# A change to a kernel

A Trainium2 kernel in Tile for eight cores. Each change is traced through the code before it is run; then its result is given, and at the end why.

## The inputs

From the reference program:

~~~python
D_MODEL = 1024
BATCH = 1
SEQ = 512
DEPTH = 2
N_MIXERS = 2
N_POOL_LAYERS = (DEPTH + 1) // 2
N_SSM_LAYERS = DEPTH // 2
RMS_EPS = 1e-5
POOL_WINDOWS = (2, 4, 8, 16)
N_POOL_GROUPS = len(POOL_WINDOWS)
POOL_GROUP = D_MODEL // N_POOL_GROUPS
SSM_EXPAND = 2
D_INNER = SSM_EXPAND * D_MODEL
HEAD_DIM = 64
N_HEADS = D_INNER // HEAD_DIM
N_GROUPS = 4
HEADS_PER_GROUP = N_HEADS // N_GROUPS
D_STATE = 128
CONV_K = 4
CHUNK = 128
CONV_DIM = D_INNER + 2 * N_GROUPS * D_STATE
IN_PROJ_DIM = D_INNER + CONV_DIM + N_HEADS
D_FF = 4 * D_MODEL
kernel_name = "pool_ssd_interleaved_hybrid"
_drawn_inputs = setup_float32
def setup_float32(seed: int = 0) -> dict:
    key = jax.random.key(0)
    ks = jax.random.split(key, 20)
    f32 = jnp.float32
    nrm = lambda k, shape, scale: jax.random.normal(k, shape, f32) * scale
    x = jax.random.normal(ks[0], (BATCH, SEQ, D_MODEL), f32)
    norm_mix_g = 1.0 + nrm(ks[1], (DEPTH, D_MODEL), 0.05)
    norm_mlp_g = 1.0 + nrm(ks[2], (DEPTH, D_MODEL), 0.05)
    pool_w = nrm(ks[3], (N_POOL_LAYERS, N_POOL_GROUPS, POOL_GROUP, POOL_GROUP), POOL_GROUP ** -0.5)
    pool_b = nrm(ks[4], (N_POOL_LAYERS, D_MODEL), 0.02)
    pool_scale = 0.5 + nrm(ks[5], (N_POOL_LAYERS, D_MODEL), 0.05)
    ssm_w_in = nrm(ks[6], (N_SSM_LAYERS, D_MODEL, IN_PROJ_DIM), D_MODEL ** -0.5)
    ssm_conv_w = nrm(ks[7], (N_SSM_LAYERS, CONV_K, CONV_DIM), CONV_K ** -0.5)
    ssm_conv_b = nrm(ks[8], (N_SSM_LAYERS, CONV_DIM), 0.02)
    dt0 = jnp.exp(jax.random.uniform(ks[9], (N_SSM_LAYERS, N_HEADS), f32)
                  * (math.log(0.1) - math.log(0.001)) + math.log(0.001))
    ssm_dt_bias = dt0 + jnp.log(-jnp.expm1(-dt0))
    ssm_a_log = jnp.log(jax.random.uniform(ks[10], (N_SSM_LAYERS, N_HEADS), f32, 1.0, 16.0))
    ssm_d = 1.0 + nrm(ks[11], (N_SSM_LAYERS, N_HEADS), 0.1)
    ssm_norm_g = 1.0 + nrm(ks[12], (N_SSM_LAYERS, D_INNER), 0.05)
    ssm_w_out = nrm(ks[13], (N_SSM_LAYERS, D_INNER, D_MODEL), D_INNER ** -0.5)
    mlp_w1 = nrm(ks[14], (DEPTH, D_MODEL, D_FF), D_MODEL ** -0.5)
    mlp_w2 = nrm(ks[15], (DEPTH, D_FF, D_MODEL), D_FF ** -0.5)
    final_g = 1.0 + nrm(ks[16], (D_MODEL,), 0.05)
    return {"x": x, "norm_mix_g": norm_mix_g, "norm_mlp_g": norm_mlp_g,
            "pool_w": pool_w, "pool_b": pool_b, "pool_scale": pool_scale,
            "ssm_w_in": ssm_w_in, "ssm_conv_w": ssm_conv_w, "ssm_conv_b": ssm_conv_b,
            "ssm_dt_bias": ssm_dt_bias, "ssm_a_log": ssm_a_log, "ssm_d": ssm_d,
            "ssm_norm_g": ssm_norm_g, "ssm_w_out": ssm_w_out,
            "mlp_w1": mlp_w1, "mlp_w2": mlp_w2, "final_g": final_g}
def setup_float32(seed=0):
    import zlib
    import numpy as np
    out = dict(_drawn_inputs(seed))
    spreads = {}
    factors = {'pool_b': 4.522, 'ssm_conv_b': 3.929}
    for name, (base, spread) in spreads.items():
        noise = np.random.default_rng([zlib.crc32(name.encode()), seed]).standard_normal(out[name].shape)
        drawn = base * np.exp(spread * noise) if base else spread * noise
        out[name] = __import__('jax').numpy.asarray(drawn.astype(out[name].dtype))
    for name, factor in factors.items():
        out[name] = (out[name] * factor).astype(out[name].dtype)
    return out
def setup_inputs():
    return {k: jnp.asarray(v).astype(jnp.bfloat16) for k, v in setup_float32(0).items()}
~~~

## The kernel

This version passes the check below. Parts that the changes do not touch are left out, as marked.

~~~python
import numpy as np
import ml_dtypes
import concourse.bass as bass
import concourse.tile as tile
from concourse import mybir
BF = mybir.dt.bfloat16
F32 = mybir.dt.float32
ACT = mybir.ActivationFunctionType
OP = mybir.AluOpType
GROUPS = [list(range(8))]
ALL = ("core_a", "core_b", "hbm")
EPS = 1e-5
SILU_MIN = -44.0
def input_shard_spec():
    return {
        "norm_mlp_g": (None, ALL),
        "final_g": (ALL,),
        "pool_w": (None, ("core_a", "core_b"), None, "hbm"),
        "pool_b": (None, ALL),
        "pool_scale": (None, ALL),
        "ssm_dt_bias": (None, ALL),
        "ssm_a_log": (None, ALL),
# ... lines 23 to 28 left out
TW = 656
# ... lines 30 to 43 left out
def _sel():
    t = np.zeros((8, 512), np.float32)
    for r in range(8):
        t[r, 128 * (r // 2):128 * (r // 2) + 128] = 1.0
    return t.astype(ml_dtypes.bfloat16)
class Buf:
    def __init__(self, pool, tag, shape, dt, bufs, psum=False):
        self.pool, self.tag, self.shape, self.dt, self.bufs = pool, tag, shape, dt, bufs
        self.users = []
        self.tile = None
        self.psum = psum
    @property
    def t(self):
        if self.tile is None:
            self.tile = self.pool.tile(self.shape, self.dt, name=self.tag, tag=self.tag, bufs=self.bufs)
        return self.tile
class SliceOf:
    def __init__(self, b, i):
        self.b, self.i = b, i
    @property
    def t(self):
        return self.b.t[:, self.i, :]
ORDER = []
class Net:
    def __init__(self, t, sem):
        self.t, self.sem = t, sem
        self.tag = "net"
        self.keys = [self]
class Op:
    __slots__ = ("eng", "dur", "fn", "deps", "succ", "bufs", "t0", "prio", "start", "end", "idx", "lab", "names", "lag")
LAT = {"PE": 200, "ACT": 150, "DVE": 130, "POOL": 950, "GP": 110, "SP": 0}
class Plan:
    def __init__(self):
        self.ops = []
        self.last_w = {}
        self.readers = {}
    def add(self, eng, dur, fn, r=(), w=(), t0=0):
        o = Op()
        o.eng, o.dur, o.fn, o.t0 = eng, dur, fn, t0
        o.idx = len(self.ops)
        o.lag = 0
        o.lab = [k.tag if isinstance(k, (Buf, Net)) else (k[0].tag, k[1]) if isinstance(k[0], Buf) else k for k in w]
        deps, bufs = set(), []
        for k in list(r) + list(w):
            b = k[0] if isinstance(k, tuple) else k
            if isinstance(b, Buf) and b not in bufs:
                bufs.append(b)
                b.users.append(o.idx)
        for k in r:
            if k in self.last_w:
                deps.add(self.last_w[k])
            self.readers.setdefault(k, []).append(o.idx)
        for k in w:
            if k in self.last_w:
                deps.add(self.last_w[k])
            deps.update(self.readers.get(k, ()))
            self.last_w[k] = o.idx
            self.readers[k] = []
        deps.discard(o.idx)
        o.deps, o.bufs = sorted(deps), bufs
        self.ops.append(o)
        return o
    def lat(self, a, b):
        if a.eng == b.eng and a.eng == "PE":
            return 0
        return LAT[a.eng] + a.lag
    def priorities(self):
        for o in self.ops:
            o.succ = []
        for o in self.ops:
            for d in o.deps:
                self.ops[d].succ.append(o.idx)
        for o in reversed(self.ops):
            o.prio = o.dur + max([self.lat(o, self.ops[q]) + self.ops[q].prio for q in o.succ], default=0)
# ... lines 118 to 189 left out
    def schedule(self, trials=60):
# ... lines 191 to 193 left out
        best = None
# ... lines 195 to 200 left out
        self.span, self.startt, self.endt = best
        self.order = sorted(range(len(self.ops)), key=lambda i: (self.startt[i], i))
    def follow(self, order):
        self.priorities()
        rank = {i: -k for k, i in enumerate(order)}
        self.span, self.startt, self.endt = self.simulate(rank, 0, order)
        self.order = order
    def fillers(self, fill, tags, warm0):
        spans = {}
        for i, o in enumerate(self.ops):
            for b in o.bufs:
                if b.tag in tags:
                    s = spans.setdefault(b, [self.startt[i], self.endt[i]])
                    s[0], s[1] = min(s[0], self.startt[i]), max(s[1], self.endt[i])
        after, t, prev = {}, warm0, None
        for i in [i for i in self.order if self.ops[i].eng == "PE"]:
            s = self.startt[i]
            if s - t > 220:
                best = None
                for tag, n in tags.items():
                    live = [e for b, (a, e) in spans.items() if b.tag == tag and a < s and e > s - 1]
                    past = sorted(e + 250 for b, (a, e) in spans.items() if b.tag == tag and a < s and e <= s - 1)
                    if len(live) >= n:
                        continue
                    free = n - len(live)
                    lo = max([t] + past[len(past) - free:len(past) - free + 1]) if len(past) >= free else t
                    if best is None or lo < best[0]:
                        best = (lo, tag)
                if best is not None and s - best[0] > 220:
                    n = int((s - best[0] - 100) / (0.512 if prev is not None else 0.9) / 128)
                    after.setdefault(prev, []).append(lambda n=n, tag=best[1]: fill(tag, n))
            t, prev = max(t, self.endt[i]), i
        return after
    def emit(self, after):
        for f in after.get(None, ()):
            f()
        for i in self.order:
            self.ops[i].fn()
            for f in after.get(i, ()):
                f()
def kernel(tc, ins, outs):
# ... lines 242 to 245 left out
    seltab = nc.inline_tensor(_sel(), name="kseltab")
    pid = nc.partition_id()
    grp = pid // 2
    ds = bass.ds
    mm = nc.tensor.matmul
    act = nc.scalar.activation
    vec = nc.vector
    g = nc.gpsimd
    plan = Plan()
    with tc.sbuf_pool(name="const", bufs=1) as cp, tc.sbuf_pool(name="work", bufs=2) as wp, \
            tc.psum_pool(name="psum", bufs=1) as pp:
        x_sb = [cp.tile([128, 2, 1024], BF, name=f"x{i}") for i in range(2)]
        xr = x[0].rearrange("(i j p) d -> i p j d", i=2, j=2, p=128)
        cst = cp.tile([128, TW], BF, name="cst")
        wpool = cp.tile([128, 2, 128], BF, name="wpool")
        scb = cp.tile([128, 128], BF, name="scb")
        pbr = cp.tile([1, 128], BF, name="pbr")
        v0 = cp.tile([128, 4], BF, name="v0")
        with nc.allow_non_contiguous_dma(reason="small vectors"):
            nc.sync.dma_start(x_sb[0][:, 0, :], xr[0, :, 0, :])
            nc.scalar.dma_start(x_sb[0][:, 1, :], xr[0, :, 1, :])
            nc.scalar.preload_act_table_set("natural_log_exp_and_others")
            nc.sync.dma_start(cst[:, 0:400], tab[ds(pid * 128, 128), 0:400])
            nc.sync.dma_start(v0[:, 0:2], ins["norm_mix_g"][0, ds(grp * 256, 256)].rearrange("(r p) -> p r", p=128))
            nc.sync.dma_start(wpool[:], ins["pool_w"][0, 0].rearrange("(c p) o -> p c o", p=128))
            g.dma_start(v0[:, 2:4], ins["norm_mlp_g"][:, :].rearrange("r p -> p r"))
            g.dma_start(scb[:], ins["pool_scale"][0].partition_broadcast(128))
            g.dma_start(pbr[:], ins["pool_b"][:, :])
        NR = 32
        vr = cp.tile([NR, 128], BF, name="vr")
        vec.memset(vr[:], 0.0)
        hv = cp.tile([128, 3, 4], BF, name="hv")
        selt = cp.tile([8, 512], BF, name="selt")
        w1 = [cp.tile([128, 8, 512], BF, name=f"w1_{l}") for l in range(2)]
        w2 = [cp.tile([128, 4, 1024], BF, name=f"w2_{l}") for l in range(2)]
        win = cp.tile([128, 8, 640], BF, name="win")
        wdt = cp.tile([128, 8, 4], BF, name="wdt")
        wo = cp.tile([128, 2, 1024], BF, name="wo")
        def load_w1(l, ks=range(8)):
            for k in ks:
                nc.sync.dma_start(w1[l][:, k, :], ins["mlp_w1"][l, k * 128:(k + 1) * 128, :])
        def load_w2(l, ns=range(2)):
            for n in ns:
                for k in range(4):
                    nc.sync.dma_start(w2[l][:, k, n * 512:(n + 1) * 512],
                                      ins["mlp_w2"][l, k * 128:(k + 1) * 128, n * 512:(n + 1) * 512])
        load_w1(0, range(7))
        def loads_0(payload):
            vec.tensor_copy(w1[0][0:1, 7, 0:1], payload.t[0:1, 0:1])
            load_w1(0, range(7, 8))
# ... lines 296 to 309 left out
        def load_win(c0, off, w):
            for n in range(4):
                ksl = slice(2 * n, 2 * n + 2)
                nc.sync.dma_start(win[:, ksl, c0:c0 + w], wi[:, ksl, ds(off, w)])
        def load_small():
            p = pool_pid[0]
            gq = p // 2
            bc = gq * 128 + (p % 2) * 512
            g.dma_start(vr[6:7, :], ins["norm_mix_g"][1:2, ds(p * 128, 128)])
            g.dma_start(vr[7:8, :], ins["final_g"][:].unsqueeze(0))
            g.dma_start(vr[8:10, :], ins["ssm_norm_g"][0].rearrange("(r p) -> r p", p=128))
            for c in range(2):
                g.dma_start(vr[10 + 4 * c:14 + 4 * c, :], cw[0, :, ds(p * 256 + 128 * c, 128)])
            g.dma_start(vr[18:22, :], cw[0, :, ds(bc + 2048, 128)])
            g.dma_start(vr[26:28, :], cb[0, ds(p * 256, 256)].rearrange("(r p) -> r p", p=128))
            g.dma_start(vr[28:29, :], cb[0:1, ds(bc + 2048, 128)])
            for i, n in enumerate(("ssm_dt_bias", "ssm_a_log", "ssm_d")):
                g.dma_start(hv[:, i, :], ins[n][0].partition_broadcast(128))
        def loads_2(payload):
            vec.tensor_copy(win[0:1, 0, 384:385], payload.t[0:1, 0:1])
            load_win(384, pid * 256, 256)
            for k in range(2):
                for n in range(2):
                    nc.sync.dma_start(wo[:, k, n * 512:(n + 1) * 512],
                                      ins["ssm_w_out"][0, k * 128:(k + 1) * 128, n * 512:(n + 1) * 512])
        ident = cst[:, 272:400]
        tri = cst[:, 400:528]
        slo = cst[:, 528:656]
        ones = cp.tile([128, 128], BF, name="ones")
        vec.memset(ones[:], 1.0)
        epsc = cp.tile([128, 1], F32, name="epsc")
        vec.memset(epsc[:], EPS)
        onec = cp.tile([128, 1], F32, name="onec")
        vec.memset(onec[:], 1.0)
        uin = cp.tile([128, 3, 515], BF, name="uin")
        vec.memset(uin[:, :, 0:3], 0.0)
        vc0 = cp.tile([128, 4], F32, name="vc0")
        stat = cp.tile([128, 8], F32, name="stat")
        rst = cp.tile([128, 4], F32, name="rst")
        blend = cp.tile([128, 4, 144], BF, name="blend")
        vc = cp.tile([128, NR], F32, name="vc")
        abc = cp.tile([128, 4], F32, name="abc")
        dcol = cp.tile([128, 2], F32, name="dcol")
        dd = cp.tile([128, 2, 128], BF, name="dd")
        diag = cp.tile([128, 12, 128], BF, name="diag")
        wo2 = wo
        def B(tag, shape, dt=BF, bufs=2):
            return Buf(wp, tag, shape, dt, bufs)
        def P(tag, bufs=1, dt=F32):
            return Buf(pp, tag, [128, 512], dt, bufs, True)
        def M():
            return P("mm", 4)
        def pe(n, fn, r, w, t0=0):
            return plan.add("PE", n * 0.512, fn, r, w, t0)
        def dve(n, fn, r, w, speed=1, t0=0, k=1):
            return plan.add("DVE", k * 62 + n / (0.96 * speed), fn, r, w, t0)
        def sca(n, fn, r, w, ptr=0, t0=0, k=1):
            return plan.add("ACT", k * (52 + 93 * ptr) + n * 0.84, fn, r, w, t0)
        def gp(n, fn, r, w):
            return plan.add("GP", 60 + n * 2.05, fn, r, w)
        def f2(ap):
            return ap.rearrange("p a f -> p (a f)")
        AG = "R p f -> S p R f"
        ROW = "R p f -> S (R p) f"
        A2A = "R p S f -> S p R f"
        T_AG, T_ROW = 1460, 60
        blocks = [{}]
        old, spare = [], []
        cc, scope = [None], [None]
        def N(name, shape):
            if len(blocks) == 2 and shape == [128, 8, 256]:
                t = old.pop(0)
            elif len(blocks) == 2 and shape == [128, 8, 128]:
                if not spare:
                    t = old.pop(0)
                    spare.extend(f2(t[:])[:, i * 1024:(i + 1) * 1024].rearrange("p (a f) -> p a f", a=8) for i in range(2))
                    b = Net(spare.pop(0), len(blocks[-1]))
                    blocks[-1][b] = t
                else:
                    b = Net(spare.pop(0), len(blocks[-1]))
                    blocks[-1][b] = None
                return b
            else:
                t = cp.tile(shape, BF, name=f"{name}_{len(blocks)}_{len(blocks[-1])}")
            b = Net(t, len(blocks[-1]))
            blocks[-1][b] = t
            return b
        def halves(b):
            n = b.t.shape[-1] // 2
            b.keys = []
            for i in range(2):
                q = Net(b.t[:, :, i * n:(i + 1) * n], b.sem if i == 0 else len(blocks[-1]))
                if i:
                    blocks[-1][q] = None
                b.keys.append(q)
            return b.keys
        def open_block(q):
            if scope[0] is not None:
                scope[0].__exit__(None, None, None)
            scope[0] = tc.collective(replica_groups=GROUPS, shared_outs=[t[:] for t in blocks[q].values() if t is not None], sems=len(blocks[q]))
            cc[0] = scope[0].__enter__()
        def next_block():
            keys = list(blocks[0])
            old.extend(t for t in blocks[0].values() if t is not None and len(t.shape) == 3)
            blocks.append({})
            plan.add("POOL", 300, lambda: open_block(1), [], keys + ["block"])
        def send(dst, src, pattern, dur, keys):
            def fn():
                kw = {"rearrange": pattern} if pattern.startswith("R p S") else {"repeat": pattern}
                sem = cc[0].sems[dst.sem]
                i0 = cc[0].remote_dma_broadcast_einops(dst.t[:], src.t[:], remote_sem=sem, **kw)
                cc[0].wait_inc(sem, i0, acquire=[dst.t[:]])
            o = plan.add("POOL", dur, fn, keys + ["block"], [dst])
            if dur == T_ROW and len(blocks) == 1:
                o.lag = 600
        def rowsum(sq, srcs, n=256):
            sp = P("sm")
            row = B("row", [1, n])
            pe(n * len(srcs) + 100, lambda: [mm(sp.t[:, 0:n], ones[:], q(), start=i == 0, stop=i == len(srcs) - 1)
                                             for i, q in enumerate(srcs)], sq, [sp])
            sca(n, lambda: act(row.t[:], sp.t[0:1, 0:n], ACT.Copy), [sp], [row])
            return row
        def rstd_bc(trow, power, dt, tag, tr=0):
            sp = P("sm")
            t = B("lnt", [128, 256], F32)
            r = B(tag, [128, 256], dt)
            pe(680, lambda: mm(sp.t[:, 0:256], ones[0:8, :], trow.t[:], start=True, stop=True), [trow], [sp], tr)
            sca(256, lambda: act(t.t[:], sp.t[:, 0:256], ACT.Ln, bias=epsc[:], scale=1.0 / 1024), [sp], [t], 1)
            sca(256, lambda: act(r.t[:], t.t[:], ACT.Exp, scale=power), [t], [r])
            return r
# ... lines 440 to 444 left out
        def share(hf, payload, row):
            ag[hf] = N("ag", [128, 8, 256])
            tiny[hf] = N("trow", [8, 256])
            send(ag[hf], payload, AG, T_AG, [payload])
            send(tiny[hf], row, ROW, T_ROW, [row])
        def square(hh):
            hsq = B("hsq", [128, 256])
            sca(256, lambda: act(hsq.t[:], hh.t[:], ACT.Square), [hh], [hsq])
            return hsq
        def pool_consts():
            dve(4, lambda: vec.tensor_copy(vc0[:], v0[:]), [], ["vc0"], 1, 4200)
            dve(128, lambda: vec.tensor_mul(pbr[:], pbr[:], scb[0:1, :]), [], ["pbr"], 2, 4850)
            dve(256, lambda: vec.tensor_tensor(wpool[:], wpool[:], scb[:].unsqueeze(1).to_broadcast([128, 2, 128]), OP.mult),
                [], ["wpool"], 2, 4800)
        pool_pid, pe_pid, row_sent = [], [], [None]
        def pool_stage(hf):
            ag[hf] = N("ag", [128, 8, 256])
            halves(ag[hf])
            hh, hsq = B(f"h{hf}", [128, 256], F32), B("hsq", [128, 256])
            h[hf] = hh
            for c in range(2):
                pool_tokens(hf, c, hh, hsq)
            row = rowsum([(hsq, 0), (hsq, 1)], [lambda: hsq.t[:]])
            tiny[hf] = N("trow", [8, 256])
            send(tiny[hf], row, ROW, T_ROW, [row])
            row_sent[0] = row
        def chans(jj, ic):
            return x_sb[jj // 2][:, jj % 2, ds(pe_pid[0] // 2 * 256 + ic * 128, 128)]
        def pool_tokens(hf, c, hh, hsq):
            jj = 2 * hf + c
            tx = (2900, 3700, 10800, 13200)[jj]
# ... lines 476 to 483 left out
            def rs_():
                act(lt.t[:], stat[:, jj:jj + 1], ACT.Ln, bias=stat[:, 4 + jj:5 + jj])
                act(rst[:, jj:jj + 1], lt.t[:], ACT.Exp, scale=-0.5)
            sca(180, rs_, [("stat", jj), ("stat", 4 + jj)], [lt, ("rst", jj)], 1, 0, 2)
            def bl():
                if jj == 0:
                    vec.tensor_scalar(blend[:, 0, 0:128], cst[:, 0:128], rst[:, 0:1], None, OP.mult)
                else:
                    vec.tensor_scalar(blend[:, jj, :], cst[:, 128:272], rst[:, jj:jj + 1], None, OP.mult)
# ... lines 493 to 501 left out
                def mixf(ic=ic, mix=mix):
                    mm(mix.t[:, 0:128], chans(jj, ic), blend[:, jj, 0:128], start=True, stop=jj == 0)
                    if jj > 0:
                        mm(mix.t[:, 0:16], chans(jj - 1, ic), blend[:, jj - 1, 128:144], start=False, stop=True)
# ... lines 506 to 513 left out
            def resf():
                mm(pps.t[:, 0:128], x_sb[hf][:, c, ds(pe_pid[0] * 128, 128)], ident, start=True, stop=False)
                mm(pps.t[:, 0:128], pbr[:], ones[0:1, :], start=False, stop=False)
            pe(362, resf, ["pbr", "peid"], [pps], max(tg, tx))
            def poolf():
                for ic in range(2):
                    mm(pps.t[:, 0:128], wpool[:, ic, :], mixT.t[:, ic, :], start=False, stop=ic == 1)
# ... lines 521 to 531 left out
            if jj == 3:
                dve(1, lambda: loads_2(payload), [payload, "loads_1"], ["loads_2"])
        def pre_gain(hf, gcol, key):
            hh = h[hf]
            b = hg[hf] = B(f"hg{hf}", [128, 256], F32)
            dve(256, lambda: vec.tensor_scalar(b.t[:], hh.t[:], gcol, None, OP.mult), [hh, (hh, 0), (hh, 1), key], [b], 1.3)
        def update(hf, t, gcol, key):
            payload = B("payload", [128, 256])
            hgb, ho = hg[hf], h[hf]
            hn = h[hf] = B(f"h{hf}", [128, 256], F32)
            dve(256, lambda: vec.scalar_tensor_tensor(payload.t[:], t.t[:, 0:256], gcol, hgb.t[:], OP.mult, OP.add),
                [t, hgb, key], [payload], 0.8)
            dve(256, lambda: vec.tensor_add(hn.t[:], ho.t[:], t.t[:, 0:256]), [ho, (ho, 0), (ho, 1), t], [hn])
            return payload, square(hn)
        def mlp(l, hf, pieces=((0, 256),)):
# ... lines 547 to 550 left out
            for mp in range(2):
# ... lines 552 to 554 left out
                def upf(m, q, ks, first, last, p=p, mp=mp):
                    o = m * 256 + q * 128
                    for k in ks:
                        c0 = (2 * mp + m) * 128
                        mm(p.t[:, o:o + 128], w1[l][:, k, c0:c0 + 128], a.t[:, k, q * 128:(q + 1) * 128],
                           start=first and k == 0, stop=last and k == 7)
                for i, (ks, tw, q, m) in enumerate(parts):
                    one = len(split) == 1
                    first, last = one or i == 0, one or i == 7
                    more = [] if one or i == 0 else [(p, 0, 0)] if i < 7 else [(p, y, z) for y in range(2) for z in range(2)]
                    pe(128 * len(ks), lambda m=m, q=q, ks=ks, f=upf, first=first, last=last: f(m, q, ks, first, last),
                       [a.keys[q], ("w1", l)] + more, [(p, m, q)], tw)
                pk = [(p, m, q) for m in range(2) for q in range(2)]
                for m0, m1 in (((0, 2),), ((0, 1), (1, 2)))[mp] if late else ():
                    n = 256 * (m1 - m0)
                    r = B("relu", [128, n], BF, 4)
                    sca(n, lambda p=p, m0=m0, m1=m1, r=r: act(r.t[:], p.t[:, m0 * 256:m1 * 256], ACT.Relu), pk, [r])
                    dve(n, lambda r=r, q0=2 * mp + m0, q1=2 * mp + m1: vec.tensor_mul(f2(u.t[:, q0:q1, :]), r.t[:], r.t[:]),
                        [r], [(u, 2 * mp + m) for m in range(m0, m1)], 2)
                for m in () if late else range(2):
                    r = B("relu", [128, 256], BF, 4)
                    dve(256, lambda p=p, m=m, r=r: vec.scalar_tensor_tensor(r.t[:], p.t[:, m * 256:(m + 1) * 256], 0.0, r1.t[:],
                                                                            OP.max, OP.mult), pk + [r1], [r], 0.8)
                    sca(256, lambda r=r, q=2 * mp + m: act(u.t[:, q, :], r.t[:], ACT.Square), [r], [(u, 2 * mp + m)])
            uk = [(u, k) for k in range(4)]
            res = []
            for t0, n in pieces:
                src = B("rss" if n == 256 else "rsq", [128, 8, n])
                per = 512 // n
                def part(p, off, c, ks, t0=t0, n=n):
                    for k in ks:
                        mm(p.t[:, off:off + n], w2[l][:, k, c * 128:(c + 1) * 128], u.t[:, k, t0:t0 + n],
                           start=k == 0, stop=k == 3)
                for cp_ in range(8 // per):
                    p = M()
                    cs = range(per * cp_, per * cp_ + per)
                    if cp_ == 0 and n == 256:
                        p2 = M()
                        pe(1536, lambda p=p, p2=p2: [part(p, 0, 0, range(3)), part(p2, 0, 1, range(3))], uk[:3] + [("w2", l)], [p, p2],
                           12400 if l == 0 and hf == 0 else 0)
                        pe(512, lambda p=p, p2=p2: [part(p, 0, 0, [3]), part(p2, 0, 1, [3])], uk[3:], [p, p2])
                        for i, q in enumerate((p, p2)):
                            sca(256, lambda q=q, i=i, src=src: act(src.t[:, i, :], q.t[:, 0:256], ACT.Copy), [q], [(src, i)])
                        continue
                    for c in cs:
                        pe(4 * n, lambda p=p, c=c, part=part, n=n, per=per: part(p, c % per * n, c, range(4)), uk + [("w2", l)], [(p, c % per)],
                           (12400 if c < 4 else 14800) if l == 0 and hf == 0 else 0)
                    pk = [(p, i) for i in range(per)]
                    o = lambda src=src, cs=cs: f2(src.t[:, cs[0]:cs[-1] + 1, :])
                    if n < 256 and cp_ % 2 == 0:
                        dve(512, lambda p=p, o=o: vec.tensor_copy(o(), p.t[:]), pk, [(src, c) for c in cs])
                    else:
                        sca(512, lambda p=p, o=o: act(o(), p.t[:], ACT.Copy), pk, [(src, c) for c in cs])
                dst = N("rsd", [128, 8, 256]) if n == 256 else N("rsq", [128, 8, n])
                send(dst, src, A2A, T_AG * n // 256, [(src, i) for i in range(8)])
                if l == 1 and hf == 1:
                    t = P("tp" if t0 == 0 else "y")
                    def red(t=t, dst=dst, n=n):
                        for k in range(8):
                            mm(t.t[:, 0:n], ident, dst.t[:, k, :], start=k == 0, stop=k == 7)
                    pe(8 * n, red, [dst], [t])
                    res.append(t)
                    continue
                s4, s2, s1 = B("s4", [128, 4, n]), B("s2", [128, 2, n]), B("s1", [128, n])
                dve(4 * n, lambda dst=dst, s4=s4: vec.tensor_add(s4.t[:], dst.t[:, 0:4, :], dst.t[:, 4:8, :]), [dst], [s4], 2)
                dve(2 * n, lambda s2=s2, s4=s4: vec.tensor_add(s2.t[:], s4.t[:, 0:2, :], s4.t[:, 2:4, :]), [s4], [s2], 2)
                dve(n, lambda s1=s1, s2=s2: vec.tensor_add(s1.t[:], s2.t[:, 0, :], s2.t[:, 1, :]), [s2], [s1], 2)
                t = B("st", [128, n])
                dve(n, lambda t=t, s1=s1: vec.tensor_mul(t.t[:], s1.t[:], r1.t[:]), [s1, r1], [t], 2)
                res.append(t)
            return res
        def ssm_consts():
            vps = P("tb", 1, BF)
            pe(64, lambda: nc.tensor.transpose(vps.t[:, 0:NR], vr[:], ident[0:NR, 0:NR]), [], [vps], 21000)
            dve(32, lambda: vec.tensor_copy(vc[:], vps.t[:, 0:NR]), [vps], ["vc"])
            sca(4, lambda: act(abc[:], hv[:, 1, :], ACT.Exp), [], ["abc"], 0, 21000)
            dve(4, lambda: vec.tensor_scalar(abc[:], abc[:], -1.0, None, OP.mult), [], ["abc"])
            def dcs():
                for j in range(2):
                    vec.tensor_copy(dcol[0:64, j:j + 1], hv[0:64, 2, 2 * j:2 * j + 1])
                    vec.tensor_copy(dcol[64:128, j:j + 1], hv[64:128, 2, 2 * j + 1:2 * j + 2])
            dve(4, dcs, [], ["dcol"], 1, 21000, 4)
            dve(256, lambda: [vec.tensor_scalar(dd[:, j, :], ident, dcol[:, j:j + 1], None, OP.mult) for j in range(2)],
                ["dcol"], ["dd"], 1.3, 0, 2)
            for q in range(6):
                dve(256, lambda q=q: [vec.tensor_scalar(diag[:, i, :], ident, vc[:, 10 + i:11 + i], None, OP.mult)
                                      for i in (2 * q, 2 * q + 1)], ["vc"], [("diag", q // 2)], 1.3, 0, 2)
            for k in range(2):
                dve(1024, lambda k=k: vec.tensor_scalar(wo2[:, k, :], wo[:, k, :], vc[:, 8 + k:9 + k], None, OP.mult),
                    ["vc"], [("wo2", k)], 3, 30500)
        def ssm_in(hf):
            d = {}
            a, tr = ag[hf], tiny[hf]
            r1 = rstd_bc(tr, -0.5, F32, "r1")
            dp = M()
            def dtf():
                for j in range(2):
                    for k in range(8):
                        mm(dp.t[:, 4 * j:4 * j + 4], a.t[:, k, j * 128:(j + 1) * 128], wdt[:, k, :], start=k == 0, stop=k == 7)
            def dtr_():
                for j in range(2):
                    mm(dp.t[:, 8 + j:9 + j], tr.t[:, j * 128:(j + 1) * 128], ones[0:8, 0:1], start=True, stop=True)
            pe(740, dtf, [a], [(dp, 0)])
            pe(120, dtr_, [tr], [(dp, 1)])
            rc, dtr = B("rc", [128, 2], F32), B("dtr", [128, 2, 4], F32)
            na, dt = B("na", [128, 2, 4], F32), B("dt", [128, 2, 4], F32)
            adt, ec = B("adt", [128, 2, 4]), B("ec", [128, 2, 4])
            def rcf():
                act(rc.t[:], dp.t[:, 8:10], ACT.Ln, bias=epsc[:], scale=1.0 / 1024)
                act(rc.t[:], rc.t[:], ACT.Exp, scale=-0.5)
            sca(180, rcf, [(dp, 1)], [rc], 1, 0, 2)
            dve(140, lambda: [vec.scalar_tensor_tensor(dtr.t[:, j, :], dp.t[:, 4 * j:4 * j + 4], rc.t[:, j:j + 1],
                                                       hv[:, 0, :], OP.mult, OP.add) for j in range(2)],
                [rc, (dp, 0)], [dtr], 1, 0, 2)
            dve(10, lambda: vec.scalar_tensor_tensor(na.t[:], dtr.t[:], -1.0, dtr.t[:], OP.mult, OP.min), [dtr], [na])
            def naf():
                act(na.t[:], na.t[:], ACT.Exp)
                act(na.t[:], na.t[:], ACT.Ln, bias=onec[:])
            sca(220, naf, [], [na], 1, 0, 2)
# ... lines 674 to 682 left out
                def f(i, j):
                    for k in range(8):
                        mm(p.t[:, i * 256:(i + 1) * 256], win[:, k, j * 128:(j + 1) * 128], a.t[:, k, :], start=k == 0, stop=k == 7)
# ... lines 686 to 709 left out
                def convf(q=q, js=js):
                    for i, j in enumerate(js):
                        for k in range(4):
                            mm(q.t[:, i * 256:(i + 1) * 256], diag[:, 4 * j + k, :],
                               uin[:, j, 256 * hf + k:256 * hf + k + 256], start=k == 0, stop=k == 3)
                pe(1024 * m, convf, [("uin", hf, name), ("uin", 0, name)] + [("diag", j) for j in js], [q])
                cv = B("cv", [128, m, 256])
                def cvf(q=q, js=js, cv=cv):
                    for i, j in enumerate(js):
                        act(cv.t[:, i, :], q.t[:, i * 256:(i + 1) * 256], ACT.Identity, bias=vc[:, 26 + j:27 + j])
# ... lines 720 to 731 left out
            def zvf():
                vec.tensor_tensor(zv.t[:], p.t[:].rearrange("p (a f) -> p a f", a=2), rb(), OP.mult)
# ... lines 734 to 746 left out
            def abf():
                for hd in range(4):
                    mm(ab.t[:, hd * 128:(hd + 1) * 128], lh.t[:, hd, :], tri, start=True, stop=True)
# ... lines 750 to 759 left out
            def tbf():
                for j in range(2):
                    nc.tensor.transpose(tb.t[:, j * 128:(j + 1) * 128], xs.t[:, j, cs], ident)
                if not last:
                    nc.tensor.transpose(tb.t[:, 256:384], bc.t[:, 0, cs], ident)
# ... lines 765 to 770 left out
                def ebf():
                    for hd in range(4):
                        mm(eb.t[:, hd * 128:(hd + 1) * 128], ec.t[:, c, hd:hd + 1].to_broadcast([128, 128]), ident,
                           start=True, stop=True)
# ... lines 775 to 777 left out
                def csf():
                    vec.tensor_tensor(csT.t[:], eb4(), bc.t[:, 1, cs].unsqueeze(1).to_broadcast([128, 4, 128]), OP.mult)
                    vec.tensor_copy(cdec.t[:], eb4()[:, :, 127])
# ... lines 781 to 815 left out
        def ssm_out(hf, c, d):
# ... lines 817 to 824 left out
                def f(p=p, cp_=cp_):
                    for o in range(4):
                        for k in range(2):
                            c0 = (4 * cp_ + o) * 128
                            mm(p.t[:, o * 128:(o + 1) * 128], wo2[:, k, c0:c0 + 128], yz.t[:, k, cs], start=k == 0, stop=k == 1)
# ... lines 830 to 839 left out
            def f():
                for q in range(4):
                    mm(p.t[:, q * 128:(q + 1) * 128], selt[:, q * 128:(q + 1) * 128], trow.t[:], start=True, stop=True)
# ... lines 843 to 849 left out
            def m():
                for q in range(4):
                    mm(total.t[:, 0:128], ident, s4.t[:, q, :], start=q == 0, stop=q == 3)
# ... lines 853 to 859 left out
            send(ag[hf].keys[c], payload, AG, T_AG // 2, [payload])
        def final(hf, t0, n, t):
            m = n // 128
            sl = slice(t0, t0 + n)
            fb, hn, hsq = B("payload", [128, n]), B("hfin", [128, n], F32), B("hsq", [128, n])
            hgb, ho = hg[hf], h[hf]
            dve(n, lambda: vec.scalar_tensor_tensor(fb.t[:], t.t[:, 0:n], fin_g, hgb.t[:, sl], OP.mult, OP.add),
                [t, hgb, "vc"], [fb], 0.8)
            dve(n, lambda: vec.tensor_add(hn.t[:], ho.t[:, sl], t.t[:, 0:n]), [ho, (ho, 0), (ho, 1), t], [hn])
            sca(n, lambda: act(hsq.t[:], hn.t[:], ACT.Square), [hn], [hsq])
            sp, tb = P("sm"), P("tb", 1, BF)
            pay, dst = B("fpay", [128, m, 130], BF, 3), N("fdst", [128, m, 8, 130])
            dve(2, lambda: vec.memset(pay.t[:, :, 128:130], 0.0), [], [(pay, 0)])
            pe(50 * m, lambda: [mm(sp.t[:, j:j + 1], hsq.t[:, j * 128:(j + 1) * 128], ones[:, 0:1], start=True, stop=True)
                                for j in range(m)], [hsq], [sp])
            pe(n, lambda: [nc.tensor.transpose(tb.t[:, j * 128:(j + 1) * 128], fb.t[:, j * 128:(j + 1) * 128], ident)
                           for j in range(m)], [fb], [tb])
            sca(2, lambda: act(pay.t[:, :, 128], sp.t[:, 0:m], ACT.Copy), [sp], [(pay, 0)])
            dve(n, lambda: vec.tensor_copy(pay.t[:, :, 0:128], tb.t[:, 0:n].rearrange("p (a f) -> p a f", a=m)),
                [tb], [(pay, 1)], 2)
            send(dst, pay, "R p t f -> S p t R f", T_AG * n // 256, [(pay, 0), (pay, 1)])
            fs = B("fs", [128, m], F32)
            dve(20, lambda: vec.tensor_reduce(fs.t[:], dst.t[:, :, :, 128], mybir.AxisListType.X, OP.add), [dst], [fs])
            def fsf():
                act(fs.t[:], fs.t[:], ACT.Ln, bias=epsc[:], scale=1.0 / 1024)
                act(fs.t[:], fs.t[:], ACT.Exp, scale=-0.5)
            sca(180, fsf, [], [fs], 1, 0, 2)
            for j in range(m):
                o = Net(x_sb[hf][:, t0 // 128 + j, :].rearrange("p (a f) -> p a f", a=8), 0)
                dve(1024, lambda j=j, o=o: vec.tensor_scalar(o.t[:], dst.t[:, j, :, 0:128], fs.t[:, j:j + 1], None, OP.mult),
                    [dst, fs], [o], 3)
                r0 = hf * 256 + t0 + j * 128
                plan.add("SP", 600, lambda o=o, r0=r0: nc.sync.dma_start(out[0, r0:r0 + 128, :], f2(o.t[:])), [o], [("out", hf, r0)])
        mix_g1, fin_g, mlp_g1 = vc[:, 6:7], vc[:, 7:8], vc0[:, 3:4]
        plan.add("PE", 10, lambda: pe_pid.append(nc.tensor.partition_id()), [], ["peid"], 2500)
        pool_consts()
        pool_stage(0)
        plan.add("GP", 1100, lambda: pool_pid.append(g.partition_id()), [row_sent[0]], ["poolid"])
        plan.add("GP", 4800, load_small, [], ["poolid"])
        pool_stage(1)
        ssm_consts()
        d = [None, None]
        for hf in range(2):
            pre_gain(hf, mix_g1, "vc")
            payload, hsq = update(hf, mlp(0, hf)[0], mix_g1, "vc")
            share(hf, payload, rowsum([hsq], [lambda hsq=hsq: hsq.t[:]]))
        for hf in range(2):
            d[hf] = ssm_in(hf)
        next_block()
        def late_loads():
            g.tensor_copy(w1[1][0:8, :, 0:1], tiny_in[1].t[:, 0:8].unsqueeze(2))
            g.tensor_copy(w2[1][0:8, :, 0:1024:512], tiny_in[1].t[:, 0:8].rearrange("p (a b) -> p a b", b=2))
            load_w1(1)
            load_w2(1)
        tiny_in = list(tiny)
        plan.add("SP", 15000, late_loads, [tiny_in[1]], [("w1", 1), ("w2", 1)])
        for hf in range(2):
            pre_gain(hf, mlp_g1, "vc0")
            ag[hf] = N("ag", [128, 8, 256])
            halves(ag[hf])
            d[hf]["h"], h[hf], d[hf]["hsq"] = h[hf], B(f"h{hf}", [128, 256], F32), B("hsq", [128, 256])
            for c in range(2):
                scan(hf, c, d[hf])
                ssm_out(hf, c, d[hf])
            hsq = d[hf]["hsq"]
            row = rowsum([(hsq, 0), (hsq, 1)], [lambda hsq=hsq: hsq.t[:]])
            tiny[hf] = N("trow", [8, 256])
            send(tiny[hf], row, ROW, T_ROW, [row])
        for hf in range(2):
            pre_gain(hf, fin_g, "vc")
            pieces = ((0, 256),) if hf == 0 else ((0, 128), (128, 128))
            for (t0, n), t in zip(pieces, mlp(1, hf, pieces)):
                final(hf, t0, n, t)
        def fill(tag, n):
            p = P(tag, 4 if tag == "mm" else 1)
            for c in range(0, n, 4):
                w = 128 * min(4, n - c)
                mm(p.t[:, 0:w], ones[:], ones[:, 0:1].to_broadcast([128, w]), start=True, stop=True)
        if ORDER:
            plan.follow(ORDER)
        else:
            plan.schedule()
        eng = mybir.EngineType
        with tc.manual_schedule(engines={eng.PE, eng.DVE, eng.Activation, eng.Pool, eng.SP}):
            open_block(0)
            plan.emit(plan.fillers(fill, {"y": 1, "tp": 1, "sm": 1, "mm": 4}, 500))
            scope[0].__exit__(None, None, None)
~~~

## The check

Each version is built for the chip and then run in the instruction-level simulator with its race detector on. The run must end, and the outputs must be finite and agree with the reference within bounds. A version can fail by a data race, a semaphore race, a deadlock, NaN or inf, wrong values, a read of memory that it has not written, or a refusal by the build. The simulator fills memory that was never written with NaN and refuses most reads of bytes that still belong to an earlier tile. Tile gives a tile its slot at its first write; tiles of one tag take their slots in the order in which the code first writes them, while other ready work may be reordered; a deadlock over slots is found when the kernel is built. The race detector takes semaphore waits and drains, with what follows from them, as order. Queue order serves between TensorE's matmuls and transposes, except in the row-tile case below; on another engine it does not order a compute instruction's write after an earlier compute instruction's read, whatever the distance. It also counts as data races, when nothing orders them, two engines on one PSUM bank and 32-partition quadrant, reads included; two matmuls from different row tiles of one tiling mode into one bank and quadrant; and two Pool instructions in which different Q7 cores both read or both write the same 16 partitions, the cores being counted from each operand's start partition. A wait on an engine's compute instruction covers its earlier compute instructions. Most reads of SBUF or PSUM bytes last written under another tensor's name are refused, padding included.

## Change 1, to the kernel above

~~~diff
--- before.py
+++ after.py
@@ -63,7 +63,32 @@
     @property
     def t(self):
         return self.b.t[:, self.i, :]
-ORDER = []
+ORDER = [
+    450, 0, 4, 5, 6, 21, 20, 7, 8, 1, 9, 11, 10, 2, 3, 22, 28, 12, 13, 14, 23, 15, 24, 26, 17, 18, 19, 27, 25, 16,
+    29, 30, 31, 33, 34, 32, 35, 91, 36, 92, 37, 38, 101, 103, 94, 39, 104, 93, 95, 96, 40, 41, 97, 98, 102, 99,
+    105, 106, 107, 42, 108, 100, 88, 109, 48, 43, 111, 44, 110, 46, 89, 112, 113, 47, 45, 55, 90, 54, 118, 49, 56,
+    62, 117, 50, 52, 53, 57, 51, 121, 119, 114, 120, 116, 115, 124, 122, 58, 60, 123, 59, 61, 63, 142, 125, 64,
+    72, 67, 68, 65, 149, 74, 76, 66, 75, 73, 69, 77, 126, 148, 70, 78, 143, 80, 79, 144, 87, 71, 138, 151, 82, 84,
+    145, 83, 81, 150, 146, 127, 139, 152, 147, 154, 153, 140, 128, 156, 155, 141, 129, 130, 163, 132, 164, 131,
+    133, 267, 161, 136, 165, 134, 160, 135, 166, 86, 162, 137, 157, 85, 167, 158, 159, 194, 168, 169, 185, 184,
+    215, 186, 187, 205, 188, 189, 170, 181, 190, 216, 171, 182, 191, 172, 268, 183, 173, 192, 206, 175, 193, 217,
+    301, 176, 340, 177, 269, 218, 178, 174, 309, 219, 180, 207, 179, 270, 195, 302, 220, 196, 303, 223, 197, 208,
+    221, 198, 199, 222, 236, 224, 209, 226, 225, 210, 247, 200, 237, 211, 201, 238, 212, 202, 248, 203, 239, 213,
+    240, 227, 257, 241, 249, 228, 214, 242, 250, 229, 243, 204, 230, 231, 244, 245, 304, 310, 274, 251, 258, 275,
+    305, 277, 278, 252, 232, 271, 306, 307, 253, 259, 312, 254, 246, 233, 272, 234, 308, 235, 279, 341, 255, 260,
+    385, 265, 280, 349, 261, 386, 311, 377, 262, 256, 266, 342, 273, 383, 344, 317, 263, 315, 378, 350, 323, 343,
+    313, 318, 276, 264, 345, 379, 384, 319, 314, 346, 321, 320, 281, 325, 347, 316, 287, 322, 282, 355, 348, 380,
+    283, 324, 288, 327, 353, 351, 352, 381, 328, 326, 382, 354, 285, 284, 357, 329, 289, 356, 363, 358, 286, 359,
+    387, 364, 330, 290, 360, 291, 331, 361, 388, 365, 292, 389, 394, 362, 293, 390, 392, 395, 391, 366, 367, 294,
+    393, 332, 396, 295, 368, 397, 334, 296, 333, 335, 370, 369, 398, 336, 298, 297, 399, 411, 300, 371, 299, 400,
+    401, 337, 372, 338, 402, 339, 373, 403, 374, 376, 375, 405, 404, 406, 412, 462, 407, 463, 413, 527, 414, 516,
+    408, 424, 409, 470, 410, 417, 467, 415, 464, 517, 468, 465, 422, 466, 418, 416, 421, 419, 423, 420, 477, 427,
+    425, 475, 428, 426, 478, 434, 433, 469, 435, 476, 471, 440, 473, 472, 481, 439, 474, 479, 482, 436, 441, 437,
+    480, 429, 438, 430, 499, 502, 431, 500, 501, 432, 485, 503, 442, 513, 484, 496, 497, 495, 494, 486, 498, 483,
+    512, 511, 504, 487, 488, 490, 491, 443, 528, 489, 530, 492, 444, 529, 445, 493, 532, 446, 539, 510, 531, 505,
+    448, 508, 514, 507, 533, 447, 506, 449, 538, 509, 452, 451, 518, 515, 454, 453, 455, 534, 519, 535, 520, 536,
+    541, 521, 537, 540, 522, 543, 542, 456, 544, 457, 460, 523, 458, 461, 524, 545, 459, 525, 546, 526, 547, 548,
+]
 class Net:
     def __init__(self, t, sem):
         self.t, self.sem = t, sem
@@ -227,7 +252,7 @@
                     if best is None or lo < best[0]:
                         best = (lo, tag)
                 if best is not None and s - best[0] > 220:
-                    n = int((s - best[0] - 100) / (0.512 if prev is not None else 0.9) / 128)
+                    n = int((s - best[0] - 100) / (0.512 if s > 8000 else 0.9) / 128)
                     after.setdefault(prev, []).append(lambda n=n, tag=best[1]: fill(tag, n))
             t, prev = max(t, self.endt[i]), i
         return after
@@ -254,6 +279,8 @@
     plan = Plan()
     with tc.sbuf_pool(name="const", bufs=1) as cp, tc.sbuf_pool(name="work", bufs=2) as wp, \
             tc.psum_pool(name="psum", bufs=1) as pp:
+        ones = cp.tile([128, 128], BF, name="ones")
+        vec.memset(ones[:], 1.0)
         x_sb = [cp.tile([128, 2, 1024], BF, name=f"x{i}") for i in range(2)]
         xr = x[0].rearrange("(i j p) d -> i p j d", i=2, j=2, p=128)
         cst = cp.tile([128, TW], BF, name="cst")
@@ -335,8 +362,6 @@
         ident = cst[:, 272:400]
         tri = cst[:, 400:528]
         slo = cst[:, 528:656]
-        ones = cp.tile([128, 128], BF, name="ones")
-        vec.memset(ones[:], 1.0)
         epsc = cp.tile([128, 1], F32, name="epsc")
         vec.memset(epsc[:], EPS)
         onec = cp.tile([128, 1], F32, name="onec")
@@ -348,6 +373,8 @@
         rst = cp.tile([128, 4], F32, name="rst")
         blend = cp.tile([128, 4, 144], BF, name="blend")
         vc = cp.tile([128, NR], F32, name="vc")
+        dg = cp.tile([128, 128], BF, name="dg")
+        last_out = cp.tile([64, 1024], BF, name="last_out")
         abc = cp.tile([128, 4], F32, name="abc")
         dcol = cp.tile([128, 2], F32, name="dcol")
         dd = cp.tile([128, 2, 128], BF, name="dd")
@@ -579,8 +606,8 @@
             uk = [(u, k) for k in range(4)]
             res = []
             for t0, n in pieces:
-                src = B("rss" if n == 256 else "rsq", [128, 8, n])
-                per = 512 // n
+                src = B("rss" if n == 256 else "rsq" if n == 128 else "rse", [128, 8, n])
+                per = min(512 // n, 4)
                 def part(p, off, c, ks, t0=t0, n=n):
                     for k in ks:
                         mm(p.t[:, off:off + n], w2[l][:, k, c * 128:(c + 1) * 128], u.t[:, k, t0:t0 + n],
@@ -602,18 +629,13 @@
                     pk = [(p, i) for i in range(per)]
                     o = lambda src=src, cs=cs: f2(src.t[:, cs[0]:cs[-1] + 1, :])
                     if n < 256 and cp_ % 2 == 0:
-                        dve(512, lambda p=p, o=o: vec.tensor_copy(o(), p.t[:]), pk, [(src, c) for c in cs])
+                        dve(n * per, lambda p=p, o=o, w=n * per: vec.tensor_copy(o(), p.t[:, 0:w]), pk, [(src, c) for c in cs])
                     else:
-                        sca(512, lambda p=p, o=o: act(o(), p.t[:], ACT.Copy), pk, [(src, c) for c in cs])
+                        sca(n * per, lambda p=p, o=o, w=n * per: act(o(), p.t[:, 0:w], ACT.Copy), pk, [(src, c) for c in cs])
                 dst = N("rsd", [128, 8, 256]) if n == 256 else N("rsq", [128, 8, n])
                 send(dst, src, A2A, T_AG * n // 256, [(src, i) for i in range(8)])
                 if l == 1 and hf == 1:
-                    t = P("tp" if t0 == 0 else "y")
-                    def red(t=t, dst=dst, n=n):
-                        for k in range(8):
-                            mm(t.t[:, 0:n], ident, dst.t[:, k, :], start=k == 0, stop=k == 7)
-                    pe(8 * n, red, [dst], [t])
-                    res.append(t)
+                    res.append(dst)
                     continue
                 s4, s2, s1 = B("s4", [128, 4, n]), B("s2", [128, 2, n]), B("s1", [128, n])
                 dve(4 * n, lambda dst=dst, s4=s4: vec.tensor_add(s4.t[:], dst.t[:, 0:4, :], dst.t[:, 4:8, :]), [dst], [s4], 2)
@@ -625,23 +647,24 @@
             return res
         def ssm_consts():
             vps = P("tb", 1, BF)
-            pe(64, lambda: nc.tensor.transpose(vps.t[:, 0:NR], vr[:], ident[0:NR, 0:NR]), [], [vps], 21000)
+            pe(64, lambda: nc.tensor.transpose(vps.t[:, 0:NR], vr[:], ident[0:NR, 0:NR]), [], [vps], 16400)
             dve(32, lambda: vec.tensor_copy(vc[:], vps.t[:, 0:NR]), [vps], ["vc"])
-            sca(4, lambda: act(abc[:], hv[:, 1, :], ACT.Exp), [], ["abc"], 0, 21000)
+            sca(4, lambda: act(abc[:], hv[:, 1, :], ACT.Exp), [], ["abc"], 0, 18600)
             dve(4, lambda: vec.tensor_scalar(abc[:], abc[:], -1.0, None, OP.mult), [], ["abc"])
             def dcs():
                 for j in range(2):
                     vec.tensor_copy(dcol[0:64, j:j + 1], hv[0:64, 2, 2 * j:2 * j + 1])
                     vec.tensor_copy(dcol[64:128, j:j + 1], hv[64:128, 2, 2 * j + 1:2 * j + 2])
-            dve(4, dcs, [], ["dcol"], 1, 21000, 4)
+            dve(4, dcs, [], ["dcol"], 1, 18600, 4)
             dve(256, lambda: [vec.tensor_scalar(dd[:, j, :], ident, dcol[:, j:j + 1], None, OP.mult) for j in range(2)],
                 ["dcol"], ["dd"], 1.3, 0, 2)
             for q in range(6):
                 dve(256, lambda q=q: [vec.tensor_scalar(diag[:, i, :], ident, vc[:, 10 + i:11 + i], None, OP.mult)
                                       for i in (2 * q, 2 * q + 1)], ["vc"], [("diag", q // 2)], 1.3, 0, 2)
+            dve(128, lambda: vec.tensor_scalar(dg[:], ident, fin_g, None, OP.mult), ["vc"], ["dg"], 1.3)
             for k in range(2):
                 dve(1024, lambda k=k: vec.tensor_scalar(wo2[:, k, :], wo[:, k, :], vc[:, 8 + k:9 + k], None, OP.mult),
-                    ["vc"], [("wo2", k)], 3, 30500)
+                    ["vc"], [("wo2", k)], 3, 26500)
         def ssm_in(hf):
             d = {}
             a, tr = ag[hf], tiny[hf]
@@ -890,8 +913,46 @@
                     [dst, fs], [o], 3)
                 r0 = hf * 256 + t0 + j * 128
                 plan.add("SP", 600, lambda o=o, r0=r0: nc.sync.dma_start(out[0, r0:r0 + 128, :], f2(o.t[:])), [o], [("out", hf, r0)])
+        def last_terms(hf):
+            hi, lo = B("hhi", [128, 256], BF, 1), B("hlo", [128, 256], BF, 1)
+            hk = [h[hf], (h[hf], 0), (h[hf], 1)]
+            sca(256, lambda hh=h[hf]: act(hi.t[:], hh.t[:], ACT.Copy), hk, [hi])
+            dve(256, lambda hh=h[hf]: vec.tensor_sub(lo.t[:], hh.t[:], hi.t[:]), hk + [hi], [lo])
+            return hi, lo
+        def final_t(hf, t0, n, dst, hi, lo, i):
+            tags = ((P("tp"), P("y")), (M(), M()), (M(), M()))[i]
+            mats = (lambda: ident, lambda: dg[:])
+            for q in range(2):
+                def early(q=q):
+                    for k, v in enumerate((hi, lo)):
+                        mm(tags[q].t[0:n, 0:128], v.t[:, t0:t0 + n], mats[q](), start=k == 0, stop=False)
+                pe(256, early, [hi, lo, "dg"], [tags[q]])
+            for q in range(2):
+                def red(q=q):
+                    for k in range(8):
+                        mm(tags[q].t[0:n, 0:128], dst.t[:, k, :], mats[q](), start=False, stop=k == 7)
+                pe(1024, red, [dst], [tags[q]])
+            pay, every = B("fpay", [n, 130], BF, 3), N("fdst", [n, 8, 130])
+            scr = B("fsq", [n, 128])
+            sca(128, lambda: act(scr.t[:], tags[0].t[0:n, 0:128], ACT.Square, accum_out=pay.t[:, 128:130].bitcast(F32)),
+                [tags[0]], [scr, (pay, 0)], 1)
+            dve(128, lambda: vec.tensor_copy(pay.t[:, 0:128], tags[1].t[0:n, 0:128]), [tags[1]], [(pay, 1)])
+            send(every, pay, AG, T_AG * n // 256, [(pay, 0), (pay, 1)])
+            fs = B("fs", [n, 1], F32)
+            dve(20, lambda: vec.tensor_reduce(fs.t[:], every.t[:, :, 128:130].bitcast(F32), mybir.AxisListType.XY, OP.add),
+                [every], [fs])
+            def fsf():
+                act(fs.t[:], fs.t[:], ACT.Ln, bias=epsc[0:n, :], scale=1.0 / 1024)
+                act(fs.t[:], fs.t[:], ACT.Exp, scale=-0.5)
+            sca(180, fsf, [], [fs], 1, 0, 2)
+            where = (x_sb[1][:, 0, :], x_sb[1][0:64, 1, :], last_out[:])[i]
+            o = Net(where.rearrange("p (a f) -> p a f", a=8), 0)
+            dve(1024, lambda: vec.tensor_scalar(o.t[:], every.t[:, :, 0:128], fs.t[:, 0:1], None, OP.mult),
+                [every, fs], [o], 3)
+            r0 = hf * 256 + t0
+            plan.add("SP", 600, lambda: nc.sync.dma_start(out[0, r0:r0 + n, :], f2(o.t[:])), [o], [("out", hf, r0)])
         mix_g1, fin_g, mlp_g1 = vc[:, 6:7], vc[:, 7:8], vc0[:, 3:4]
-        plan.add("PE", 10, lambda: pe_pid.append(nc.tensor.partition_id()), [], ["peid"], 2500)
+        plan.add("PE", 10, lambda: pe_pid.append(nc.tensor.partition_id()), [], ["peid"], 1500)
         pool_consts()
         pool_stage(0)
         plan.add("GP", 1100, lambda: pool_pid.append(g.partition_id()), [row_sent[0]], ["poolid"])
@@ -925,11 +986,12 @@
             row = rowsum([(hsq, 0), (hsq, 1)], [lambda hsq=hsq: hsq.t[:]])
             tiny[hf] = N("trow", [8, 256])
             send(tiny[hf], row, ROW, T_ROW, [row])
-        for hf in range(2):
-            pre_gain(hf, fin_g, "vc")
-            pieces = ((0, 256),) if hf == 0 else ((0, 128), (128, 128))
-            for (t0, n), t in zip(pieces, mlp(1, hf, pieces)):
-                final(hf, t0, n, t)
+        pre_gain(0, fin_g, "vc")
+        final(0, 0, 256, mlp(1, 0)[0])
+        hi, lo = last_terms(1)
+        pieces = ((0, 128), (128, 64), (192, 64))
+        for i, ((t0, n), dst) in enumerate(zip(pieces, mlp(1, 1, pieces))):
+            final_t(1, t0, n, dst, hi, lo, i)
         def fill(tag, n):
             p = P(tag, 4 if tag == "mm" else 1)
             for c in range(0, n, 4):
@@ -942,5 +1004,5 @@
         eng = mybir.EngineType
         with tc.manual_schedule(engines={eng.PE, eng.DVE, eng.Activation, eng.Pool, eng.SP}):
             open_block(0)
-            plan.emit(plan.fillers(fill, {"y": 1, "tp": 1, "sm": 1, "mm": 4}, 500))
+            plan.emit(plan.fillers(fill, {"y": 1, "tp": 1, "sm": 1, "mm": 4}, 450))
             scope[0].__exit__(None, None, None)
~~~

### Trace

1. Hunks in diff order.
- `ORDER` becomes a list of 549 op indices (0 to 548), so `plan.follow(ORDER)` replaces `schedule()`.
- Filler size now keys on `s > 8000`; `warm0` is 450.
- `ones` and its memset move to the top.
- `dg` [128,128] and `last_out` [64,1024] are new.
- The `mlp` down part has tag `rse` for n=64, `per = min(512 // n, 4)` and copy widths `n * per`. For l=1, hf=1 it returns `dst` instead of reducing.
- `ssm_consts` has earlier `t0` values and one added op for `dg`.
- `last_terms` and `final_t` are new, using tags `tp`, `y`, `mm`, `fpay`, `fsq`, `fs`, `hhi`, `hlo`.
- `peid` gets `t0` 1500.
- The tail becomes pieces (0,128), (128,64), (192,64), and `pre_gain(1, fin_g)` goes.

2. Does the list cover the plan? Count back from the end. `final_t` adds early×2, red×2, Square, copy, send, reduce, `fsf`, scale and SP, which is 11 ops; three calls are 33, so 516–548. Each down piece has 2×(4+1)+1 = 11 ops, so 483–515. `last_terms` is 462 and 463. `final(0)` has 15 ops, 447–461, so its memset is 447+3 = 450. That op has no inputs and stands first in the list. `mlp(1,0)`'s down part is 429–446. The last number, 548, agrees with the plan's end, so the indices have the right meaning where countable.

3. Does the list put a reader before its writer in the tail? Tile derives order from emission. Piece 0: 485, 484, 486, 483, then copy 487; 488, 490, 491, 489, then 492; then send 493. Piece 1: 499, 502, 500, 501, then 503; 496, 497, 495, 494, then 498; then 504. Piece 2: 513, 512, 511, 510, then 514; 505, 508, 507, 506, then 509; then 515. Reductions: 527 and 528 precede 529 and 530, which follow 504; 516 and 517 precede 518 and 519, which follow 493; 538 and 539 precede 540 and 541. In each call Square and copy (531/532, 520/521, 542/543) precede the sends 533, 522, 544. No inversion here.

4. Can the constants run ahead of their loads? `ssm_consts` reads `vr`, `hv` and `wo` with no key on `load_small` or `loads_2`; only emission order protects these reads. An early transpose would read the zeros from `vec.memset(vr[:], 0.0)`, giving silent wrong values. `wo2` carries `t0` 26500; 85 and 86 stand after 72 to 84 in the list, as such ops should. Counting back puts the transpose at 72, the `vc` copy at 73 and `dg` at 84. In the list 72 comes after `37, 38, 101, 103, 94, 39`; the row send and the two GP ops fall at about 37–39, though `pool_tokens` is partly left out. By that fit `load_small` (39) is emitted well before 72, 74 and 76, and `loads_2`, at or below 68, precedes 85. `dg` (84) follows 73 and precedes every `mats[1]` use.

5. Can four `mm` slots deadlock with 527 holding one early? Walk the first writes.
- 527 takes A; 424, 470 and 417 take the other three. 419 frees 417's tile, and 477 takes that slot.
- 425 and 427 free 424's; 434 takes it, 435 frees it, and 440 takes it.
- 471 and 473 free 470's; 436 takes it. 479 and 481 free 477's, and 441 frees 440's.
- 429 needs two: live are A, 436's tile and these two, four in all. 438 then frees one for 499.
- 431 precedes 485; 503 precedes 513; 496 makes four again, and 498 frees it.
- 487 precedes 488; 528 makes four; 492 frees one.
- 532 precedes 539, and 531 precedes 505. 514 precedes 538.
The live count never passes four, and each release is emitted before the slot is wanted.

6. Are `tp`, `y` and `sm` held in conflict? 516 takes `tp` after 462, which itself needs the finished `h[1]`, so the `tp` tiles of `scan` are already consumed. `sm` runs 412/413, 408/409, 464/465, in turn. Fillers count live spans per tag before choosing one.

7. Does accumulation in the new banks hold? `early` starts with `start=k == 0` for `hi`, then adds `lo`; `red` uses `start=False`, `stop=k == 7`. Each tile owns its bank, so no other start clears its written bits. For n=64 every matmul covers partitions 0–63, the same quadrants. In the down part four columns groups share a bank, but each op completes its k=0..3 before the next, so a later start clears bits of a finished sum only; the Trainium skill's PSUM page says bits, not data, are cleared. The copy reads 0:256, exactly what was written.

8. Is the arithmetic the same? `dst[:, k, :]` as lhsT is [128, n], with `ident` as rhs [128,128], so tags[0] is the token-major sum of h+mlp. With `dg` it is scaled by `fin_g`, which came from bf16 and so stays exact. `hi + lo` carries h to about 16 bits. For l=1, hf=1 the old code also applied no factor after its sum, so the scale is already in u. `out` takes eight 128-wide blocks by R, the channel order.

9. Are the packed statistics legal? `pay.t[:, 128:130].bitcast(F32)` begins at byte 256; in `every` the row pitch is 260 bytes, a multiple of 4, so fp32 starts are aligned. It is written by `accum_out`, moved as bytes, and reduced over XY of [n,8,1] to [n,1]. ScalarE reads tags[0] and VectorE tags[1], separate banks.

10. Networks and space. `rsq` with n=128 uses one of two spares; [128,8,64] and the `fdst` tiles are fresh. Block 1 gains two semaphores. SBUF grows about 10 KiB; the printed weights take some 16+16+10+4 KiB of 208. `fpay` has four tiles on three slots; 543 can reuse one after 533 or 455, both emitted earlier. The `x_sb[1]` outputs and `last_out` are wholly written before their stores. `ones` is still written before the first filler.

11. Weighing. The riskiest access is the keyless constant reads under a frozen order; `39` ahead of `72`, with `loads_2` ahead of 85, closes it as far as the hidden op counts allow. Next is the early hold of an `mm` slot, closed by 438 and 531 preceding 499 and 505. What remains is the unseen op count of `pool_tokens` and `scan`, and the builder's acceptance of the bitcast operands. The forecast is a pass.

Verdict before the run: it passes the check (chance of passing: 80 in 100).

### Result

The version produced NaN or inf.

~~~text
concourse.bass_interp.WorkerFailure: Worker process crashed during simulation: 6 (exit code 1)
Worker 6 raised bass_rust.NonfiniteError: fpay_1811 has 1 nan elements, 0.01201923076923077%
~~~

## Trying a fix

One of 8320 elements is 0.0120192 percent, and 8320 is 64 × 130, so `fpay_1811` is the bf16 payload of a 64-token call of `final_t`. The changed line `accum_out=pay.t[:, 128:130].bitcast(F32)` stores an fp32 sum of squares over columns 128 and 129. `send` then handles `pay` as bf16. An ordinary finite sum has arbitrary low 16 bits. Where bits 14 to 7 are all ones and the seven below are not all zero, column 129 reads as a bf16 NaN, about once in 258 sums; there are 256 sums per core. Step 9 weighed only alignment. As long as `send` reads `pay` as bf16, the repair must send values that are finite as bf16. Two bf16 terms, the rounded sum and its remainder, keep the layout and nearly the old precision. The `bitcast` in the reduction must go too.

~~~diff
--- before.py
+++ after.py
@@ -934,11 +934,14 @@
                 pe(1024, red, [dst], [tags[q]])
             pay, every = B("fpay", [n, 130], BF, 3), N("fdst", [n, 8, 130])
-            scr = B("fsq", [n, 128])
-            sca(128, lambda: act(scr.t[:], tags[0].t[0:n, 0:128], ACT.Square, accum_out=pay.t[:, 128:130].bitcast(F32)),
-                [tags[0]], [scr, (pay, 0)], 1)
+            scr, ss = B("fsq", [n, 128]), B("fss", [n, 1], F32, 3)
+            def sqf():
+                act(scr.t[:], tags[0].t[0:n, 0:128], ACT.Square, accum_out=ss.t[:])
+                act(pay.t[:, 128:129], ss.t[:], ACT.Copy)
+                act(pay.t[:, 129:130], pay.t[:, 128:129], ACT.Identity, bias=ss.t[:], scale=-1.0)
+            sca(128, sqf, [tags[0]], [scr, ss, (pay, 0)], 1)
             dve(128, lambda: vec.tensor_copy(pay.t[:, 0:128], tags[1].t[0:n, 0:128]), [tags[1]], [(pay, 1)])
             send(every, pay, AG, T_AG * n // 256, [(pay, 0), (pay, 1)])
             fs = B("fs", [n, 1], F32)
-            dve(20, lambda: vec.tensor_reduce(fs.t[:], every.t[:, :, 128:130].bitcast(F32), mybir.AxisListType.XY, OP.add),
+            dve(20, lambda: vec.tensor_reduce(fs.t[:], every.t[:, :, 128:130], mybir.AxisListType.XY, OP.add),
                 [every], [fs])
             def fsf():
~~~

No fp32 bits travel as bf16 any longer: both columns hold finite rounded numbers, and the reduction adds sixteen of them into fp32. The two added activations sit inside the existing op, so the plan still has 549 ops, `ORDER` keeps its meaning and the planned durations are unchanged. Tile tracks the reads of `ss` and column 128. `fss` has three slots for three tiles. The remaining risk is an unrelated fault that the early stop hid in the reordered tail. Chance of passing: 82 in 100.

The patched version passed the check.

The pass confirms that finite bf16 terms in columns 128 and 129 clear the check; the patched version was not run on a chip. The patch removes the NaN that the check reports; the printed lines show no wrong value on a chip for it to mend. It gives up the sum's lowest bits and adds two activations inside the op; the new send terms and the new reduction were not tested apart. No other printed line packs fp32 into a bf16 tile. "Step 9 weighed only alignment" is false: it also weighed the byte move, the reduction's shape and the banks. "Column 129 reads as a bf16 NaN" names the wrong column: by the Trainium skill's VectorE page the first of two packed 16-bit elements is the low half of the 32-bit word, so the sum's low half is column 128 and its high half is column 129.

## Why change 1 failed

The simulator judges most operands that are read in the dtype of the view through which they are read, and `send` reads `pay` through `src.t[:]`, with no bitcast, as bf16; which instruction tripped it is not shown. Before the change, `final` wrote the statistic with `act(pay.t[:, :, 128], sp.t[:, 0:m], ACT.Copy)`, a true bf16 element, after zeroing `128:130`. On a chip the failing version's send only moves bytes and its reduction reads the sum through `bitcast(F32)`, so only the checker objects.

The trace in hindsight. Step 9 went wrong. It cleared "written by `accum_out`, moved as bytes, and reduced over XY" after checking alignment, shape and banks. It never asked what the low half of an fp32 looks like to a finiteness check on a bf16 read of the tile, although the check states that NaN fails a version.

The printed lines were enough to raise the question: `B("fpay", [n, 130], BF, 3)` stands beside `.bitcast(F32)`, and eight cores give 2048 low halves, of which about 8 would be expected to hit if their bits are spread evenly.

Step 11 then ranked the frozen order and the `mm` slots as the main risks and left the bitcast as a question of builder acceptance only. The op counts of steps 2 and 3 recount correctly.

To carry over. Where a change packs fp32 values into a tile declared bf16 through `bitcast`, and an instruction or a DMA then reads them through a bf16 view, check whether the halves read as bf16 can be NaN or inf under the simulator's finiteness check; sending the value as a rounded bf16 term and its bf16 remainder avoids it.
